# A change to a kernel

A Trainium2 kernel in raw Bass. Each change is traced through the code before it is run; then its result is given, and at the end why.

## The inputs

From the reference program:

~~~python
D_MODEL = 1024
BATCH = 1
SEQ = 512
DEPTH = 2
CHUNK = 64
N_META = 16
D_FF = 2816
N_BRANCH = 3
BRANCH_W = 512
RW_HEADS = 8
RW_HEAD = 64
RW_LORA_W = 64
RW_LORA_A = 64
RW_LORA_G = 128
RW_COLS = 3 * BRANCH_W + RW_LORA_W + RW_LORA_A + RW_LORA_G
RW_GN_EPS = 64e-5
ML_HEADS = 4
ML_HEAD = 128
ML_CONV = 4
ML_CHUNK = 64
ML_COLS = 4 * BRANCH_W + 2 * ML_HEADS
DSA_HEADS = 8
DSA_HEAD = 64
DSA_LATENT = 128
IDX_HEADS = 8
IDX_HEAD = 64
TOPK_MAX = 256
QBLOCK = 128
DSA_COLS = BRANCH_W + DSA_LATENT + IDX_HEADS * IDX_HEAD + IDX_HEAD + IDX_HEADS
GATE_COLS = N_BRANCH * D_MODEL
N_IN = RW_COLS + ML_COLS + DSA_COLS + GATE_COLS
NORM_EPS = 1e-6
kernel_name = "hybrid_rwkv7_mlstm_dsa_macaron_encoder"
_drawn_inputs = setup_inputs
def setup_inputs(seed: int = 0) -> dict:
    key = jax.random.key(seed)
    ks = iter(jax.random.split(key, 32))
    f32 = jnp.float32
    def nrm(shape, scale):
        return jax.random.normal(next(ks), shape, f32) * scale
    return {
        "x": nrm((BATCH, SEQ, D_MODEL), 1.0),
        "meta_tokens": nrm((N_META, D_MODEL), 1.0),
        "norm_gain": 1.0 + nrm((DEPTH, 6, D_MODEL), 0.02),
        "ffn_w_in": nrm((DEPTH, 2, D_MODEL, 2 * D_FF), D_MODEL ** -0.5),
        "ffn_w_out": nrm((DEPTH, 2, D_FF, D_MODEL), D_FF ** -0.5),
        "w_in": nrm((DEPTH, D_MODEL, N_IN), D_MODEL ** -0.5),
        "rw_mu": jax.random.uniform(next(ks), (DEPTH, RW_COLS), f32),
        "rw_w0": jnp.linspace(-6.5, -1.5, BRANCH_W, dtype=f32) + nrm((DEPTH, BRANCH_W), 0.1),
        "rw_w_up": nrm((DEPTH, RW_LORA_W, BRANCH_W), RW_LORA_W ** -0.5),
        "rw_a0": nrm((DEPTH, BRANCH_W), 0.1),
        "rw_a_up": nrm((DEPTH, RW_LORA_A, BRANCH_W), RW_LORA_A ** -0.5),
        "rw_g_up": nrm((DEPTH, RW_LORA_G, BRANCH_W), RW_LORA_G ** -0.5),
        "rw_k_k": 0.85 + nrm((DEPTH, BRANCH_W), 0.02),
        "rw_k_a": 1.0 + nrm((DEPTH, BRANCH_W), 0.02),
        "rw_r_k": nrm((DEPTH, RW_HEADS, RW_HEAD), 0.1),
        "rw_gn_gain": 1.0 + nrm((DEPTH, BRANCH_W), 0.02),
        "rw_gn_bias": nrm((DEPTH, BRANCH_W), 0.02),
        "ml_conv_w": nrm((DEPTH, ML_CONV, 2 * BRANCH_W), ML_CONV ** -0.5),
        "ml_conv_b": nrm((DEPTH, 2 * BRANCH_W), 0.02),
        "ml_i_bias": nrm((DEPTH, ML_HEADS), 0.1),
        "ml_f_bias": jnp.linspace(3.0, 6.0, ML_HEADS, dtype=f32) + nrm((DEPTH, ML_HEADS), 0.1),
        "ml_norm_gain": 1.0 + nrm((DEPTH, BRANCH_W), 0.02),
        "dsa_kv_norm": 1.0 + nrm((DEPTH, DSA_LATENT), 0.02),
        "dsa_w_uk": nrm((DEPTH, DSA_HEADS, DSA_HEAD, DSA_LATENT), DSA_HEAD ** -0.5),
        "dsa_w_uv": nrm((DEPTH, DSA_HEADS, DSA_LATENT, DSA_HEAD), DSA_LATENT ** -0.5),
        "w_branch": nrm((DEPTH, N_BRANCH, BRANCH_W, D_MODEL), BRANCH_W ** -0.5),
        "w_out": nrm((DEPTH, D_MODEL, D_MODEL), D_MODEL ** -0.5),
    }
def setup_inputs(seed=0):
    import zlib
    import numpy as np
    out = dict(_drawn_inputs(seed))
    spreads = {}
    factors = {'rw_k_k': 3.073,
     'rw_gn_gain': 2.938,
     'ml_conv_b': 2.812,
     'ml_i_bias': 64.0,
     'ml_norm_gain': 2.836,
     'dsa_kv_norm': 3.766}
    for name, (base, spread) in spreads.items():
        noise = np.random.default_rng([zlib.crc32(name.encode()), seed]).standard_normal(out[name].shape)
        drawn = base * np.exp(spread * noise) if base else spread * noise
        out[name] = __import__('jax').numpy.asarray(drawn.astype(out[name].dtype))
    for name, factor in factors.items():
        out[name] = (out[name] * factor).astype(out[name].dtype)
    return out
~~~

## The kernel

This version passes the check below. Parts that the changes do not touch are left out, as marked.

~~~python
import math
from contextlib import ExitStack
import numpy as np
import concourse.bass as bass
from concourse import mybir
F32 = mybir.dt.float32
F32R = mybir.dt.float32r
ALU = mybir.AluOpType
ACT = mybir.ActivationFunctionType
AX = mybir.AxisListType.X
ds = bass.ds
P = 128
D_MODEL, SEQ, N_META, DEPTH, D_FF = 1024, 512, 16, 2, 2816
# ... lines 14 to 26 left out
CH = 64
NG = -(-T // CH)
# ... lines 29 to 39 left out
EARLY = 4
# ... lines 41 to 52 left out
class Chain:
# ... lines 54 to 62 left out
    def leave(self, count):
        assert self.n - self.start == self.per, (self.n - self.start, self.per)
        self.n = self.start + count * self.per
        self.base = 0
def build_program(nc, x, meta_tokens, norm_gain, ffn_w_in, ffn_w_out, w_in, rw_mu, rw_w0, rw_w_up,
# ... lines 68 to 71 left out
    with ctx:
# ... lines 73 to 77 left out
        def S(name):
            if name not in named:
                if len(named) == len(signals):
                    signals.append(sem(f"signal{len(signals)}"))
                named[name] = signals[len(named)]
            return named[name]
# ... lines 84 to 86 left out
        PS = ctx.enter_context(nc.psum_tensor("PS", [P, 8, 512], F32))
# ... lines 88 to 93 left out
        ones = sb(ctx, "ones", [P, P])
        half_ones = sb(ctx, "half_ones", [P, P])
        masks = sb(ctx, "masks", [P, 6, 64])
        eye2 = sb(ctx, "eye2", [P, 64])
        sel = sb(ctx, "sel", [P, 4, P])
        prm = sb(ctx, "prm", [P, G_END])
        rs = sb(ctx, "rs", [P, T])
        dve_own, act_own, pool_own, pe_own = sem("dve_own"), sem("act_own"), sem("pool_own"), sem("pe_own")
        landed = [sem(f"weights_landed{i}") for i in range(4)]
        tile_done = sem("tile_done")
        act_evac, dve_evac = sem("act_evac"), sem("dve_evac")
        loaded, loaded2, stored = sem("loaded"), sem("loaded2"), sem("stored")
        ev = {n: sem(n) for n in (
            "pe_to_act", "pe_to_dve", "act_to_pe", "act_to_dve", "dve_to_pe", "dve_to_act",
            "pool_to_dve", "pool_to_pe", "dve_to_pool", "act_to_pool", "pool_to_act")}
        def exact(dst, wh, wl, xh, xl, first, final):
            nc.tensor.matmul(dst, wh, xh, start=first, stop=False)
            nc.tensor.matmul(dst, wh, xl, start=False, stop=False)
            return nc.tensor.matmul(dst, wl, xh, start=False, stop=final)
        def of_high(dst, wh, wl, xh, first):
            nc.tensor.matmul(dst, wh, xh, start=first, stop=False)
            nc.tensor.matmul(dst, wl, xh, start=False, stop=False)
        def of_low(dst, wh, xl, final):
            return nc.tensor.matmul(dst, wh, xl, start=False, stop=final)
        def clear():
            with nc.Block() as block:
                @block.sync
                def _(sp):
                    numbers = [s.num for s in sems]
# ... lines 123 to 130 stand in the diff
            return last
        def token_sums_out(rq, nw, a, b, op0, op1):
            c = 4 * nw * (len(ST_) - 1)
            n = ST_[-1][1]
            nc.vector.tensor_scalar(rq[:, 0:c], PS[:, 0, 0:c], a, b, op0, op1)
            return nc.vector.tensor_scalar(rq[0:n, c:c + 4 * nw], PS[0:n, 0, c:c + 4 * nw], a, b, op0, op1)
        def token_spread(lhs, m):
            for j, (t0, n) in enumerate(ST_):
                last = nc.tensor.matmul(spread(m)[:, t0:t0 + n], lhs(j)[0:n], ident[0:n, 0:n], start=True, stop=True)
            return last
        def token_square_sums(bank, src, first, last):
            for j, (t0, n) in enumerate(ST_):
                ins = nc.tensor.matmul(PS[0:n, bank, 64 * j:64 * j + 64], src[:, t0:t0 + n], ones[:, 0:64],
                                       start=first and j == 0, stop=last, skip_group_check=True)
            return ins
        def early_sums(pe):
            pe.wait_ge(S("out_put"), KD - 1)
            pe.wait_ge(S("added"), KD - 2)
            token_square_sums(POST_BANK, ssq[:, 2], True, False)
        def spread(m):
            return PS[:, 2 * m:2 * m + 2].rearrange("p a n -> p (a n)")[:, 0:T]
        def halves(ap):
            return ap.rearrange("p (a n) -> p a n", a=2)
        class Params:
            def __init__(self, st):
                self.pa = sb(st, "pa", [P, P])
                self.pb = sb(st, "pb", [P, P])
            def load(self, sp, l):
# ... lines 159 to 165 left out
                for src in (rw_mu, rw_w0, rw_a0, rw_k_k, rw_k_a, None, rw_gn_gain, rw_gn_bias,
                            ml_norm_gain, dsa_kv_norm):
                    if src is None:
# ... lines 169 to 172 left out
                    n = src.shape[-1] // P
                    sp.dma_start(pb[at:at + n, :], src[ds(l, 1)].rearrange("a (k p) -> (a k) p", p=P)
# ... lines 175 to 177 left out
            def turn(self, pe, bank):
                pe.wait_ge(S("params_come"), 13 * 16)
                nc.tensor.transpose(bank[:, 0:G_MU], self.pa[0:G_MU, :], ident[0:G_MU, 0:G_MU])
                n = G_END - G_MU
                nc.tensor.transpose(bank[:, G_MU:G_END], self.pb[0:n, :], ident[0:n, 0:n]
                                    ).then_inc(S("params_turned"), 1)
            def out(self, v, bank):
                v.wait_ge(S("params_turned"), 1)
                nc.vector.tensor_copy(prm[:], bank[:, 0:G_END]).then_inc(S("params"), 1)
        def phase_start(st):
            xt = sb(st, "xt", [P, 5, D_MODEL])
            firstp = Params(st)
            with nc.Block() as block:
# ... lines 191 to 197 left out
                def _(g):
# ... lines 199 to 203 left out
                    g.memset(ones[:], 1.0).then_inc(S("ones_set"), 1)
# ... lines 205 to 211 left out
                    for kind, (value, step, base, blocks) in enumerate((
# ... lines 213 to 215 left out
                        for b in (0, 64):
# ... lines 217 to 221 left out
                            if blocks == "same":
# ... lines 223 to 226 left out
                            if blocks == "below":
# ... lines 228 to 259 left out
        class Lead:
            def __init__(self, st, ring, pre, banks, later):
# ... lines 262 to 264 left out
                self.bank = banks[0]
# ... lines 266 to 272 left out
            def scalar(self, act, between=None):
                nc.scalar.activation(self.rq[:, 0], ones[:, 0:8], ACT.Sqrt).then_inc(S("table"), 1)
# ... lines 275 to 279 left out
                for k in range(KD):
# ... lines 281 to 285 left out
                    nc.scalar.activation(self.ring[k % 2], h[:, k], ACT.Square).then_inc(S("squares"), 1)
# ... lines 287 to 305 left out
            def occupy(self, pe, count):
                for _ in range(count):
                    nc.tensor.matmul(self.idle, ones[:], ones[:], start=True, stop=True)
            def tensor_post(self, pe):
                token_square_sums(POST_BANK, ssq[:, 1], False, True).then_inc(S("summed"), 1)
                self.occupy(pe, 4)
                self.spread_out(pe, 0)
                self.occupy(pe, 12 if self.later else 8 if self.pre is not None else 0)
            def tensor_square(self, pe, k):
                pe.wait_ge(S("squares"), k + 1)
                if not self.later:
                    token_square_sums(self.bank, self.ring[k % 2], k == 0, k == KD - 1).then_inc(S("h_summed"), 1)
                    self.occupy(pe, 1 if k < KD - 1 else 4)
                    return
                for a in range(2):
                    last = nc.tensor.matmul(self.wide_sums[:, a], ones[:], self.ring[k % 2][:, a * H2:(a + 1) * H2],
                                            start=k == 0, stop=k == KD - 1)
                last.then_inc(S("h_summed"), 1)
            def factor(self, v, own, x):
# ... lines 325 to 327 left out
                sums = PS[:, self.bank if x else POST_BANK]
# ... lines 329 to 374 left out
        def phase_post_norm(st):
            lead = Lead(st, None, None, (4, 6, 0), False)
            with nc.Block() as block:
                @block.scalar
                def _(act):
                    lead.scalar(act)
                @block.tensor
                def _(pe):
                    lead.tensor_post(pe)
                @block.vector
                def _(v):
                    lead.vector(v)
# ... lines 387 to 414 left out
        def phase_ffn(hh, hl, l, which, pre, gain, cut):
            with ExitStack() as st:
# ... lines 417 to 428 left out
                lead = Lead(st, [hid[:, 0], hid[:, 1]], pre, (6, 4, 0), True)
                nextp = Params(st) if which and l + 1 < DEPTH else None
                with nc.Block() as block:
                    @block.sync
                    def _(sp):
                        def load(n, r, src):
                            sp.wait_ge(S("split"), n + 1)
                            sp.sem_inc(S("asked"), 1)
                            sp.dma_start(W[:, r, 0:src.shape[1]], src).then_inc(landed[r], 16)
# ... lines 438 to 440 left out
                        if nextp:
                            nextp.load(sp, l + 1)
# ... lines 443 to 463 left out
                    def _(pe):
# ... lines 465 to 478 left out
                        lead.tensor_post(pe)
                        for k in range(KD):
                            pe.wait_ge(S("u_high"), k + 1)
                            j, tiles = k % 4, [(s, a, cut.span(a)) for s in range(2) for a in range(cut.a)]
                            for s, a, half in tiles:
# ... lines 484 to 488 left out
                            for s, a, half in tiles:
                                n = 2 * (k // 4) + s
                                last = of_low(PS[:, 2 * s + a, 0:cut.n], WH[:, n, j], ul[:, k, half], k == KD - 1)
                                if j == 3 and a == cut.a - 1:
                                    last.then_inc(S("unit_done"), 1)
                            lead.tensor_square(pe, k)
                        pe.sem_inc(dve_evac, 4)
                        tile(0, 2)
                        pe.wait_ge(S("sums_read"), 1)
                        tile(0, 3)
                        with pe.Fori(1, NI) as i:
                            for s in range(4):
                                tile(i, s)
                        for u in range(NOUT):
                            m, (k0, nk) = u // len(PARTS), PARTS[u % len(PARTS)]
                            pe.wait_ge(S("split"), NIN + u + 1 + R)
                            if k0 == 0:
                                if m < 4:
                                    pe.wait_ge(dve_evac, 2 * KF + m + 1)
                                else:
                                    pe.wait_ge(S("out_put"), m - 3)
                            for k in range(k0, k0 + nk):
                                if m == 0 and (k % 4 == 0 or k == KF - 1):
                                    pe.wait_ge(S("hidden_low"), k + 1 if k >= KF - 2 else min(k + 4, KF - 2))
                                for a in range(cut.a):
                                    half = cut.span(a)
                                    last = exact(PS[:, 2 * (m % 4) + a, 0:cut.n], WH[:, u % R, k - k0], WL[:, u % R, k - k0],
                                                 hh[:, k, half], hl[:, k, half], k == 0, k == KF - 1)
                            last.then_inc(S("unit_done"), 1)
                        if nextp:
# ... lines 519 to 525 stand in the diff
                        def high(n, turn, r, nk):
                            act.wait_ge(landed[r], 16 * turn + 16)
                            act.wait_ge(S("unit_done"), n + 1)
                            act.sem_inc(S("act_passed"), 1)
                            nc.scalar.activation(WH[:, r, 0:nk], W[:, r, 0:nk], ACT.Copy).then_inc(S("high"), 1)
                        def silu(i, j):
                            act.wait_ge(S("gate_out"), 2 * i + j + 1)
                            nc.scalar.activation(sg[:, j, cut.t0:T], sg[:, j, cut.t0:T], ACT.Silu).then_inc(act_evac, 1)
                        def first_high(act, k):
                            for n in {None: (0, 1), 0: (2,), 1: (3,), 5: (4,), 6: (5,), 7: (6,)}.get(k, ()):
                                high(n, n // R, n % R, 4)
                        lead.scalar(act, first_high)
                        high(7, 1, 3, 4)
                        silu(0, 0)
                        with act.Fori(1, NI) as i:
                            for s in range(4):
                                for q in range(2):
                                    high(8 * i + 2 * s + q, 2 * i + (2 * s + q) // R, (2 * s + q) % R, 4)
                                if s == 0:
                                    silu(i - 1, 1)
                                if s == 2:
                                    silu(i, 0)
                        for u in range(NOUT):
                            n = NIN + u
                            high(n, n // R, u % R, PARTS[u % len(PARTS)][1])
                            if u == 0:
                                silu(NI - 1, 1)
                            if u >= 9 and u % 6 == 3:
                                out.put(act, u // 6 - 1, R + NIN + u - 3)
                        out.put(act, KD - 1, R + NIN + NOUT)
                    @block.vector
                    def _(v):
                        lead.vector(v)
# ... lines 559 to 585 left out
                        if nextp:
                            v.wait_ge(S("gs"), 1)
                            nextp.out(v, PS[:, 0])
# ... lines 589 to 592 left out
        def phase_merge(gates, vg, y0, y_of, mh, ml, ring, l, gain, cut, st):
# ... lines 594 to 615 left out
            NG = 2 * KD - EARLY
            done = S("unit_done")
            out = Out(st, gain, 1.0, done, cut)
            with nc.Block() as block:
                @block.sync
                def _(sp):
                    for u, (kind, s, m, k0) in enumerate(units):
# ... lines 623 to 626 left out
                        src = (wb[:, 4 * s:4 * s + 4, m * P:(m + 1) * P] if kind == "b" else
                               wo[:, k0:k0 + 4, m * P:(m + 1) * P] if kind == "o" else
                               wv[:, k0:k0 + 4, C_GATE + s * D_MODEL + m * P:C_GATE + s * D_MODEL + (m + 1) * P])
                        sp.dma_start(W[:, u % R], src).then_inc(landed[u % R], 16)
# ... lines 631 to 670 left out
                def _(pe):
                    for u, (kind, s, m, k0) in enumerate(units):
# ... lines 673 to 683 left out
                        else:
                            if k0 == 0:
                                if m < 2:
                                    pe.wait_ge(act_evac, NG - 1 + m)
# ... lines 688 to 703 left out
                    for _ in range(5):
                        nc.tensor.matmul(PS[:, 0, 0:P], ones[:], ones[:], start=True, stop=True)
# ... lines 706 to 767 left out
        def phase_rwkv(pj, pj_dsa, tok, y_of, l, st):
            s1, s2, s3, s4 = (sb(st, f"rw_s{i}", [P, 4, T]) for i in range(4))
# ... lines 770 to 782 left out
            per_parity = half_ones[:].rearrange("p (a b) -> p a b", b=64)[:, :, 0]
# ... lines 784 to 789 left out
            b_, p_, c_ = k_, a_, s4
# ... lines 791 to 796 left out
            lead = Lead(early, [s4[:, 0], s4[:, 1]], G_NORM + 2 * KD, (0, 2, 6), True)
# ... lines 798 to 806 left out
            with nc.Block() as block:
                @block.sync
                def _(sp):
                    for u in range(dense.RING):
                        dense.load(sp, u)
                    for dst, src in ((lora[0:64], rw_w_up), (lora[64:P], rw_a_up), (gup[:], rw_g_up)):
                        sp.dma_start(dst, src[ds(l, 1)].rearrange("a k n -> (a k) n")).then_inc(loaded, 16)
# ... lines 814 to 824 left out
                def _(v):
# ... lines 826 to 829 left out
                    lead.vector(v)
                    own(nc.vector.memset(rq[:], 1.0))
                    v.wait_ge(S("rs"), 1)
                    def scaled(i):
# ... lines 834 to 841 left out
                        bank = dense.bank[i]
                        nc.vector.tensor_tensor(halves(dst), PS[0:n, bank:bank + 2, 0:H2], halves(rs[0:n]), ALU.mult
# ... lines 844 to 865 left out
                    v.wait_ge(S("kappa_sums"), 1)
# ... lines 867 to 877 left out
                    for m in range(4):
                        own(nc.vector.tensor_scalar(s4[:, m], a_[:, m], col(G_KA, m), omka[:, m:m + 1],
                                                    ALU.mult, ALU.add))
                    own(nc.vector.tensor_tensor(k_, k_, s4[:], ALU.mult))
# ... lines 882 to 900 left out
                    for i in range(nrw + 4, dense.tiles):
                        scaled(i)
                @block.scalar
                def _(act):
# ... lines 905 to 910 left out
                    def decay(dst, src, scale):
                        nc.scalar.activation(dst, src, ACT.Exp, scale=scale).then_inc(S("decays"), 1)
# ... lines 913 to 927 left out
                    lead.scalar(act, first_high)
# ... lines 929 to 952 left out
                    nc.scalar.activation(s4[:], kh, ACT.Square).then_inc(S("kappa_squares"), 1)
# ... lines 954 to 970 left out
                def _(pe):
# ... lines 972 to 975 left out
                        for a in range(2):
                            last = nc.tensor.matmul(slot(i)[:, a], lora[b:b + 64, m * P:(m + 1) * P],
                                                    th[b:b + 64, a * H2:(a + 1) * H2], start=True, stop=True)
                        last.then_inc(S("lora"), 1)
                    def spread_out(m):
                        pe.wait_ge(S("kappa_wide"), m + 1)
                        if m >= 2:
                            pe.wait_ge(S("kappa_scaled"), m - 1)
                        for j, (t0, n) in enumerate(ST_):
                            for a0, a1, b in ((t0, min(t0 + n, H2), 0), (max(t0, H2), t0 + n, 1)):
                                if a0 < a1:
                                    last = nc.tensor.matmul(slot(m)[:, b, a0 - b * H2:a1 - b * H2], wide[0:n, m, j],
                                                            ident[0:n, a0 - t0:a1 - t0], start=True, stop=True)
                        last.then_inc(S("kappa_spread"), 1)
                    lead.tensor_post(pe)
                    dense.leading_pair(pe, lead.tensor_square)
                    dense.blocks(pe, KD)
                    pe.wait_ge(S("sums_read"), 1)
                    dense.blocks(pe, 20)
                    pe.wait_ge(S("d_out"), 4)
                    pe.wait_ge(loaded, 48)
                    pe.wait_ge(S("th"), 1)
                    for i in range(0, 8, 2):
                        lora_up(i)
                        lora_up(i + 1)
                        dense.blocks(pe, 4)
                    dense.blocks(pe, 4)
                    dense.blocks(pe, 4)
# ... lines 1004 to 1011 stand in the diff
                    pe.wait_ge(S("kappa_scaled"), 4)
                    dense.blocks(pe, KD * dense.tiles - dense.given)
            clear()
            early.close()
            rec = st.enter_context(ExitStack())
            near = sb(rec, "near", [P, 4, 2, 64])
            reach = sb(rec, "reach", [P, 2, 4, 3, 64])
            tk = sb(rec, "tk", [P, 2, 3, 4, 64])
            n2, n4, carry = (sb(rec, n, [P, 4, 2, 64]) for n in ("n2", "n4", "carry"))
            n8, za, zb, inv, below = (sb(rec, n, [P, 4, 64]) for n in ("n8", "za", "zb", "inv", "below"))
            carry2, xr, x0, x1, x2 = (sb(rec, n, [P, 4, 64]) for n in ("carry2", "xr", "x0", "x1", "x2"))
            state = sb(rec, "state", [P, 2, 4, 64])
            faded = sb(rec, "faded", [P, 4, 64])
            normed = sb(rec, "normed", [P, T])
            V, BT, CT = range(3)
            READ, WITHIN, OF_KEYS = range(3)
            LEN = [min(CH, T - g * CH) for g in range(NG)]
            at = lambda g: slice(g * CH, g * CH + LEN[g])
            rows = lambda q, n: slice(64 * q, 64 * q + n)
            PAIR = ((0, 1), (2, 3))
            near_ps = PS[:, 0].rearrange("p (m k n) -> p m k n", m=4, k=2)
            reach_ps = lambda m, k: PS[:, 2 + m // 2, 192 * (m % 2) + 64 * k:192 * (m % 2) + 64 * k + 64]
            nps = lambda m, k: PS[:, 5 + m // 2, 128 * (m % 2) + 64 * k:128 * (m % 2) + 64 * k + 64]
            quarters = lambda bank, half=0: PS[:, bank, 256 * half:256 * half + 256].rearrange("p (m n) -> p m n", m=4)
            pair_ps = lambda a: PS[:, 5 + a, 0:256].rearrange("p (m k n) -> p m k n", m=2, k=2)
            turned_ps = (quarters(0, 0), quarters(0, 1), quarters(1))
            rps, sps, yps, xps, zps = quarters(1), quarters(2), quarters(3), quarters(4), quarters(7)
            with nc.Block() as block:
# ... lines 1040 to 1045 left out
                def _(v):
                    tt = nc.vector.tensor_tensor
                    nc.vector.memset(state[:, 0], 0.0).then_inc(S("state"), 1)
                    for g in range(NG + 1):
                        p = g - 1
                        if g < NG:
# ... lines 1052 to 1078 left out
                        if g < NG:
# ... lines 1080 to 1086 left out
                        if g < NG:
# ... lines 1088 to 1090 left out
                        if g and g < NG:
# ... lines 1092 to 1094 left out
                        if g < NG:
# ... lines 1096 to 1102 left out
                def _(act):
                    copy = lambda dst, src: nc.scalar.activation(dst, src, ACT.Copy)
                    for g in range(NG + 1):
# ... lines 1106 to 1111 left out
                        if g < NG:
# ... lines 1113 to 1122 left out
                        if 0 < g <= KD:
                            act.wait_ge(S("u_scaled"), g)
                            nc.scalar.activation(normed[:], normed[:], ACT.Copy, scale=lead.gain(g - 1)
# ... lines 1126 to 1128 left out
                        if g < NG and LEN[g] == CH:
# ... lines 1130 to 1137 left out
                def _(g_):
                    for g in range(NG):
# ... lines 1140 to 1143 left out
                        if g + 1 < NG:
# ... lines 1145 to 1153 left out
                def _(pe):
                    def mm(dst, lhs, rhs, start=True, stop=True):
                        return nc.tensor.matmul(dst, lhs, rhs, start=start, stop=stop, skip_group_check=True)
# ... lines 1157 to 1206 left out
                    def squares(g):
                        n = LEN[g]
                        if g:
                            pe.wait_ge(S("carry"), 2 * g)
                        pe.wait_ge(S("near"), g + 1)
                        for a in range(2):
                            for m in PAIR[a]:
                                product(nps(m, 0), near[:, m, 0], near[:, m, 1], n, n)
                                last = product(nps(m, 1), near[:, m, 1], near[:, m, 0], n, n)
                            last.then_inc(S("squared"), 1)
# ... lines 1217 to 1239 left out
                    def turns(g):
                        pe.wait_ge(S("below"), g + 1)
                        n = LEN[g]
                        for dst, src in zip(turned_ps, (v_, s1, s3)):
                            for m in range(4):
                                for q in range(2):
                                    last = mm(dst[rows(q, n), m], src[rows(q, 64), m, at(g)], eye2[rows(q, 64)])
# ... lines 1247 to 1268 left out
                        last.then_inc(S("state_made"), 1)
                    def inverses(g):
                        pe.wait_ge(S("eighth"), g + 1)
                        pe.wait_ge(S("third_factor"), g + 1)
                        for m in range(4):
                            last = product(zps[:, m], n8[:, m], za[:, m], LEN[g], LEN[g])
                        last.then_inc(S("inverse_made"), 1)
                    def outputs(p, a):
                        n, s, u = LEN[p], p % 2, solution(p)
                        for m in PAIR[a]:
                            for q in range(2):
                                mm(yps[rows(q, 64), m, 0:n], tk[rows(q, n), s, V, m],
                                   reach[rows(q, n), s, m, OF_KEYS, 0:n], start=m == 0, stop=False)
                            for q in range(2):
                                mm(yps[rows(q, 64), m, 0:n], u[rows(q, n), m], reach[rows(q, n), s, m, WITHIN, 0:n],
                                   start=False, stop=False)
                            for q in range(2):
                                last = mm(yps[rows(q, 64), m, 0:n], state[rows(q, 64), s, m], r_[rows(q, 64), m, at(p)],
                                          start=False)
                        return last
                    def carries(g, a):
                        pe.wait_ge(S("inverse"), g + 1)
                        for m in PAIR[a]:
                            product(nps(m, 0), below[:, m], inv[:, m], CH, CH)
                            last = product(nps(m, 1), inv[:, m], below[:, m], CH, CH)
                        last.then_inc(S("carry_made"), 1)
                    def double_carries(g):
                        for a in range(2):
                            pe.wait_ge(S("carry"), 2 * g + a + 1)
# ... lines 1298 to 1303 stand in the diff
                        if makes:
                            near_grams(g)
                        if g == 0:
                            turn_small()
                        if steps:
# ... lines 1309 to 1320 stand in the diff
                            third_solution(p)
                        if makes:
                            turns(g)
# ... lines 1324 to 1331 stand in the diff
                            outputs(p, 0)
                        if whole:
                            carries(g, 0)
                        if steps:
                            outputs(p, 1).then_inc(S("y_made"), 1)
# ... lines 1337 to 1342 stand in the diff
                y = yb
                pair = lambda q: PS[:, 2 * q:2 * q + 2, 0:H2]
                B_PAIR, S_PAIR, G_PAIR = (1, 2, 1, 2), (3, 1, 3, 1), (0, 2, 0, 2)
                @block.vector
                def _(v):
                    own = Chain(v, dve_own)
                    stt = nc.vector.scalar_tensor_tensor
                    def bonus_terms(m):
                        stt(out=s2[:, m], in0=r_[:, m], scalar=col(G_RK, m), in1=c_[:, m],
                            op0=ALU.mult, op1=ALU.mult).then_inc(S("bonus_terms"), 1)
                    def bonus_out(m):
                        v.wait_ge(S("bonus"), m + 1)
                        nc.vector.tensor_tensor(halves(s1[:, m]), pair(B_PAIR[m]), halves(v_[:, m]), ALU.mult
                                                ).then_inc(S("bonus_out"), 1)
                    def scaled(m):
                        v.wait_ge(S("var_spread"), m + 1)
                        nc.vector.tensor_tensor(y[:, m], y[:, m], spread(S_PAIR[m]), ALU.mult
                                                ).then_inc(S("scaled"), 1)
                    def joined(m):
                        v.wait_ge(S("scaled"), m + 1)
                        v.wait_ge(S("bonus_out"), m + 1)
                        stt(out=y[:, m], in0=y[:, m], scalar=col(G_GG, m), in1=s1[:, m], op0=ALU.mult, op1=ALU.add
                            ).then_inc(S("joined"), 1)
                    def gated(m):
                        v.wait_ge(S("joined"), m + 1)
                        v.wait_ge(S("gates"), m + 1)
                        stt(out=halves(y[:, m]), in0=halves(y[:, m]), scalar=col(G_GB, m), in1=pair(G_PAIR[m]),
                            op0=ALU.add, op1=ALU.mult).then_inc(S("gated"), 1)
                    bonus_terms(0)
# ... lines 1372 to 1397 left out
                    act.wait_ge(S("var_recip"), 1)
                    nc.scalar.activation(rq[:], rq[:], ACT.Sqrt).then_inc(S("var_rsqrt"), 1)
                @block.tensor
                def _(pe):
                    def sums(src, weights, q, name):
                        for a in range(2):
                            last = nc.tensor.matmul(pair(q)[:, a], weights, src[:, a * H2:(a + 1) * H2],
                                                    start=True, stop=True)
                        last.then_inc(S(name), 1)
                    def squares(m):
                        pe.wait_ge(S("y_squares"), m + 1)
                        for j, (t0, n) in enumerate(ST_):
                            c = 8 * j + 2 * m
                            last = nc.tensor.matmul(PS[0:n, 0, c:c + 2], s3[:, m, t0:t0 + n], per_parity,
                                                    start=True, stop=True)
                        last.then_inc(S("sum_sq"), 1)
                    def bonus(m):
                        pe.wait_ge(S("bonus_terms"), m + 1)
                        sums(s2[:, m], half_ones[:], B_PAIR[m], "bonus")
                    def spread_out(m):
                        for j, (t0, n) in enumerate(ST_):
                            for b in range(2):
                                c = 8 * j + 2 * m + b
                                last = nc.tensor.matmul(spread(S_PAIR[m])[64 * b:64 * b + 64, t0:t0 + n],
                                                        rq[0:n, c:c + 1].broadcast_to([n, 64]), ident[0:n, 0:n],
                                                        start=True, stop=True)
                        last.then_inc(S("var_spread"), 1)
                    def gates(m):
# ... lines 1426 to 1435 stand in the diff
                    bonus(2)
                    pe.wait_ge(S("bonus_out"), 2)
                    bonus(3)
                    gates(0)
                    pe.wait_ge(S("bonus_out"), 3)
                    spread_out(1)
                    pe.wait_ge(S("bonus_out"), 4)
                    gates(1)
                    for m in (2, 3):
                        pe.wait_ge(S("scaled"), m - 1)
                        spread_out(m)
                        pe.wait_ge(S("gated"), m - 1)
                        gates(m)
        class Dense:
            UK = 4
            def __init__(self, st, wv, columns, put, banks, pair=False, ring=None, ahead=(), cut=WHOLE, size=3):
                self.RING = size
                if ring:
                    self.W, self.WH, self.WL = ring
                    self.RING = self.W.shape[1]
                else:
                    self.W = sb(st, "dW", [P, self.RING, self.UK, P])
                    self.WH = sb(st, "dW_high", [P, self.RING, self.UK, P], F32R)
                    self.WL = sb(st, "dW_low", [P, self.RING, self.UK, P], F32R)
                self.ahead, self.cut = ahead, cut
                self.wv, self.columns, self.put = wv, columns, put
                self.tiles = len(columns)
                self.bank = [banks[t % len(banks)] for t in range(self.tiles)]
                self.freed = [max([x + 1 for x in range(t) if self.bank[x] == self.bank[t]], default=0)
                              for t in range(self.tiles)]
                self.per = KD // self.UK
                self.units = self.tiles * self.per
                self.given, self.split, self.emptied, self.lowered = 0, 0, 0, 0
                self.order = [(t, k0) for t in range(self.tiles) for k0 in range(0, KD, self.UK)]
# ... lines 1470 to 1472 left out
                count = [0] * self.RING
                for u in range(self.units):
                    count[u % self.RING] += 16 * len(columns[self.order[u][0]])
                    self.arrivals.append(count[u % self.RING])
                for u in range(self.units, self.units + len(ahead)):
                    count[u % self.RING] += 16
                    self.arrivals.append(count[u % self.RING])
# ... lines 1480 to 1502 left out
            def lows(self, g, count):
                while self.lowered < min(self.units, count):
                    self.low(g, self.lowered)
                    self.lowered += 1
            def product(self, u, j):
                r, (t, k0) = u % self.RING, self.order[u]
                k = k0 + j
                bank = self.bank[t]
                m = sum(n for _, _, n in self.columns[t])
                for a in range(self.cut.a):
                    half = self.cut.span(a)
                    last = exact(PS[0:m, bank + a, 0:self.cut.n], self.WH[:, r, j, 0:m], self.WL[:, r, j, 0:m],
# ... lines 1515 to 1517 left out
            def leading_pair(self, pe, behind):
                for k in range(KD):
                    j, tiles = k % self.UK, [(t, a) for t in range(2) for a in range(2)]
                    pe.wait_ge(S("u_high"), k + 1)
                    for t, a in tiles:
# ... lines 1523 to 1525 left out
                        of_high(PS[:, self.bank[t] + a, 0:H2], self.WH[:, u, j], self.WL[:, u, j],
                                uh[:, k, a * H2:(a + 1) * H2], k == 0)
                    pe.wait_ge(S("u_low"), k + 1)
                    for t, a in tiles:
                        u = 2 * (k // self.UK) + t
                        last = of_low(PS[:, self.bank[t] + a, 0:H2], self.WH[:, u, j], ul[:, k, a * H2:(a + 1) * H2],
# ... lines 1532 to 1536 left out
            def blocks(self, pe, n):
                for i in range(self.given, self.given + n):
                    u = i // self.UK
                    t, k0 = self.order[u]
                    if i % self.UK == 0:
                        pe.wait_ge(S("d_split"), u + 1)
                        if k0 == 0 and self.freed[t]:
                            pe.wait_ge(S("d_out"), self.freed[t])
                    self.product(u, i % self.UK)
                self.given += n
            def after(self, act, given, whole=True, upto=None):
                while whole and KD * (self.emptied + 1) <= given:
                    t = self.emptied
                    act.wait_ge(S("d_unit"), self.per * (t + 1))
                    bank = self.bank[t]
                    self.put(act, t, PS[:, bank:bank + self.cut.a, 0:self.cut.n]).then_inc(S("d_out"), 1)
# ... lines 1553 to 1556 left out
        def phase_dsa(pj, tok, of_ml, y_of, l, st):
# ... lines 1558 to 1585 left out
            assert given_after[-1] == dense.tiles * KD
# ... lines 1587 to 1593 left out
            with nc.Block() as block:
# ... lines 1595 to 1604 left out
                def _(pe):
# ... lines 1606 to 1640 left out
                    def values(j, a):
# ... lines 1642 to 1646 left out
                        for m in range(j + 1):
                            k0, kn = QT[m]
                            for b in range(2):
                                hd = 2 * a + b
                                last = nc.tensor.matmul(PS[64 * b:64 * b + 64, 5, 0:n], vh[0:kn, m, 64 * hd:64 * hd + 64],
                                                        pt[0:kn, b, m, 0:n], start=m == 0, stop=m == j,
                                                        skip_group_check=True)
                        last.then_inc(S("value_made"), 1)
                    pe.wait_ge(S("ckv_squares"), 1)
                    for a in range(2):
                        last = nc.tensor.matmul(PS[:, a, 0:H2], ones[:], sq[:, a * H2:(a + 1) * H2],
# ... lines 1658 to 1669 left out
                    dense.blocks(pe, START[0])
# ... lines 1671 to 1678 left out
                    dense.blocks(pe, START[1])
                    for j, (t0, n) in enumerate(QT):
                        if j + 1 < NQ:
                            index(j, 2)
                            index(j, 3)
                            if j == 0:
                                dense.blocks(pe, START[2])
# ... lines 1686 to 1689 left out
                        for hd in range(H):
# ... lines 1691 to 1694 left out
                            dense.blocks(pe, before)
                            turn(j, hd)
                            dense.blocks(pe, between)
# ... lines 1698 to 1857 left out
        def phase_mlstm(pj, vg, tok, gates, y_of, y0, ring, l, cut, st):
# ... lines 1859 to 1863 left out
            weights = sb(st, "weights", [P, T])
            weights_of = (weights[:], rs[:])
            triangle = sb(st, "triangle", [P, P])
            dd = sb(st, "dd", [P, 3, T])
            gi, gf = weights[0:4], dd[0:4, 2]
            one4 = ones[0:4, 0:1].broadcast_to([4, T])
# ... lines 1870 to 1891 left out
            assert given[-1] + TAIL == KD * dense.tiles
# ... lines 1893 to 1908 left out
            with nc.Block() as block:
                @block.sync
                def _(sp):
                    for c, src in enumerate((ml_i_bias, ml_f_bias)):
                        sp.dma_start(ibf[:, c:c + 1], src[ds(l, 1)].rearrange("a h -> h a")).then_inc(loaded, 16)
# ... lines 1914 to 1916 left out
                def _(pe):
# ... lines 1918 to 1928 left out
                    def values(e):
# ... lines 1930 to 1936 left out
                        for j0, j1 in spans(s0):
                            last = nc.tensor.matmul(
                                value_out(hd, j0, j1), vt[0:n, i, hd * P:(hd + 1) * P], ss[0:n, e % 2, j0:j1],
                                start=i == 0, stop=i == NS - 1 or j1 == P, skip_group_check=True)
                        last.then_inc(S("summed"), 1)
                    def column_sums(dst, src, hd, name):
                        for j, (t0, n) in enumerate(ST_):
                            last = nc.tensor.matmul(dst[0:n, 4 * j + hd:4 * j + hd + 1], src[:, t0:t0 + n],
                                                    ones[:, 0:1], start=True, stop=True, skip_group_check=True)
                        last.then_inc(S(name), 1)
                    def weight_sums(hd):
                        pe.wait_ge(S("weights"), NS * (hd + 1))
# ... lines 1949 to 1952 left out
                    def occupy(count):
                        for _ in range(count):
                            nc.tensor.matmul(PS[:, 6, 0:P], ones[:], ones[:], start=True, stop=True,
                                             skip_group_check=True)
# ... lines 1957 to 1977 left out
                    occupy(10)
                    dense.blocks(pe, KD)
                    pe.wait_ge(S("gates_in"), 2)
                    dense.blocks(pe, START[0] - KD)
# ... lines 1982 to 1985 left out
                    dense.blocks(pe, START[1])
                    pe.wait_ge(S("m"), 1)
                    for hd in range(H):
# ... lines 1989 to 1998 left out
                        if hd < len(BETWEEN):
                            dense.blocks(pe, BETWEEN[hd])
                    dense.blocks(pe, START[2] - sum(BETWEEN))
# ... lines 2002 to 2009 left out
                    for e, (hd, i) in enumerate(steps):
                        if e + 1 < len(steps):
                            scores(e + 1)
                        dense.blocks(pe, PER_STEP[e])
# ... lines 2014 to 2019 left out
                    dense.blocks(pe, TAIL // 2)
                    spread_factor(0)
                    dense.blocks(pe, TAIL // 2)
# ... lines 2023 to 2026 left out
                    pe.wait_ge(S("d_out"), dense.tiles)
                    occupy(6)
# ... lines 2029 to 2046 left out
                def _(v):
# ... lines 2048 to 2107 left out
                    def both(dst, src, hd):
                        nc.vector.tensor_copy(dst[:, hd:16:4], src[:, hd:16:4])
                        own(nc.vector.tensor_copy(dst[0:rest, 16 + hd:17 + hd], src[0:rest, 16 + hd:17 + hd]))
# ... lines 2111 to 2146 left out
                    for e, (hd, i) in enumerate(steps):
# ... lines 2148 to 2157 left out
                        if i:
                            v.wait_ge(S("weighed"), e + 1)
                            v.wait_ge(S("weights"), e)
                            total = weights_of[hd % 2][0:n, s0:T]
                            tt(total, total, ss[0:n, e % 2, s0:T], ALU.add
                               ).then_inc(S("weights"), 1)
# ... lines 2164 to 2179 left out
                def _(act):
# ... lines 2181 to 2220 left out
                    def root(first, last, count):
                        act.wait_ge(S("h_recip"), count)
                        r = rq[:].rearrange("p (j h) -> p j h", h=H)[:, :, first:last]
                        nc.scalar.activation(r, r, ACT.Sqrt).then_inc(S("h_rsqrt"), 1)
                    for e, (hd, i) in enumerate(steps):
# ... lines 2226 to 2229 left out
                        if i == 1:
# ... lines 2231 to 2233 left out
                            nc.scalar.activation(weights_of[hd % 2], ss[:, (e - 1) % 2], ACT.Copy).then_inc(S("weights"), 1)
# ... lines 2235 to 2248 left out
                    dense.after(act, KD * dense.tiles)
# ... lines 2250 to 2318 left out
~~~

## The check

Each version is built for the chip and then run in the instruction-level simulator with its race detector on. The run must end, and the outputs must be finite and agree with the reference within bounds. A version can fail by a data race, a semaphore race, a deadlock, NaN or inf, wrong values, a read of memory that it has not written, or a refusal by the build. The simulator fills memory that was never written with NaN and refuses most reads of bytes that still belong to an earlier tile.

## Change 1, to the kernel above

~~~diff
--- before.py
+++ after.py
@@ -123,8 +123,8 @@
                     assert numbers == list(range(numbers[0], numbers[0] + len(numbers)))
                     sp.sem_clear(range(numbers[0], numbers[-1] + 1))
             named.clear()
-        def token_sums(src, weights, nw):
-            for m in range(4):
+        def token_sums(src, weights, nw, tiles=range(4)):
+            for m in tiles:
                 for j, (t0, n) in enumerate(ST_):
                     c = 4 * nw * j + nw * m
                     last = nc.tensor.matmul(PS[0:n, 0, c:c + nw], src(m)[:, t0:t0 + n], weights, start=True, stop=True)
@@ -519,7 +519,10 @@
                             pe.wait_ge(S("out_put"), KD - 3)
                             nextp.turn(pe, PS[:, 0])
                         early_sums(pe)
-                        if not nextp:
+                        if nextp:
+                            for _ in range(5):
+                                nc.tensor.matmul(PS[:, 1, 0:P], ones[:], ones[:], start=True, stop=True)
+                        else:
                             lead.occupy(pe, 5)
                     @block.scalar
                     def _(act):
@@ -1004,8 +1007,12 @@
                     dense.blocks(pe, 4)
                     pe.wait_ge(S("kappa_squares"), 1)
                     pe.wait_ge(S("sigmoid"), 8)
-                    token_sums(lambda m: s4[:, m], per_parity, 2).then_inc(S("kappa_sums"), 1)
-                    dense.blocks(pe, 20)
+                    for m in range(4):
+                        last = token_sums(lambda m: s4[:, m], per_parity, 2, (m,))
+                        if m < 3:
+                            dense.blocks(pe, 2)
+                    last.then_inc(S("kappa_sums"), 1)
+                    dense.blocks(pe, 14)
                     for m in range(4):
                         spread_out(m)
                         dense.blocks(pe, 8)
@@ -1298,6 +1305,10 @@
                             for m in PAIR[a]:
                                 last = product(zps[:, m], carry[:, m, 1], carry[:, m, 0], CH, CH)
                         last.then_inc(S("carry2_made"), 1)
+                    def occupy(bank, count):
+                        for _ in range(count):
+                            nc.tensor.matmul(PS[:, bank, 384:512], ones[:], ones[:], start=True, stop=True,
+                                             skip_group_check=True)
                     for g in range(NG + 1):
                         p, makes, steps = g - 1, g < NG, g > 0
                         whole, was_whole = makes and LEN[g] == CH, steps and LEN[p] == CH
@@ -1309,12 +1320,18 @@
                             read(p)
                         if makes:
                             reach_grams(g)
+                        if g == NG:
+                            occupy(0, 3)
                         if steps:
                             first_solution(p)
+                        if g == NG:
+                            occupy(0, 3)
                         if makes:
                             squares(g)
                         if was_whole:
                             second_solution(p)
+                        if g == NG - 1:
+                            occupy(7, 2)
                         if makes:
                             fourths(g)
                         if was_whole:
@@ -1324,8 +1341,12 @@
                             eighths(g)
                         if steps and makes:
                             new_state(p)
+                        if g == NG - 1:
+                            occupy(3, 3)
                         if makes:
                             inverses(g)
+                        if g == NG - 1:
+                            occupy(3, 3)
                         if steps:
                             if not was_whole:
                                 pe.wait_ge(S("x0"), g)
@@ -1337,6 +1358,7 @@
                         if whole:
                             carries(g, 1)
                             double_carries(g)
+                    occupy(0, 4)
             clear()
             rec.close()
             with nc.Block() as block:
@@ -1426,10 +1448,14 @@
                         sums(pj[:, T_G], gup[:, m * P:(m + 1) * P], G_PAIR[m], "gates")
                     for m in range(4):
                         sums(y[:, m], half_ones[:], m, "sum_y")
-                    for m in range(4):
-                        squares(m)
+                    squares(0)
+                    squares(1)
                     bonus(0)
+                    squares(2)
+                    squares(3)
                     bonus(1)
+                    for _ in range(4):
+                        nc.tensor.matmul(PS[:, 6, 0:P], ones[:], ones[:], start=True, stop=True, skip_group_check=True)
                     pe.wait_ge(S("var_rsqrt"), 1)
                     spread_out(0)
                     pe.wait_ge(S("bonus_out"), 1)
~~~

### Trace

1. The diff, hunk by hunk.
 - `token_sums` gains `tiles=range(4)`. It writes PS bank 0 at `c = 4*nw*j + nw*m`.
 - FFN tail: with `nextp`, five idle matmuls go to bank 1, columns 0:128. Otherwise `lead.occupy(pe, 5)` stays.
 - RWKV dense phase: four one-tile `token_sums` calls with 2 dense blocks between them, then 14.
 - Recurrence: `occupy(bank, count)` writes columns 384:512 of banks 0, 7 and 3 at g = NG-1 and g = NG, then bank 0 four times after the loop.
 - Output phase: `bonus(0)` moves between `squares(1)` and `squares(2)`. Four idle matmuls go to bank 6.

2. `token_sums`. Any other caller would get the default and be unchanged. With `(m,)`, the lambda's own `m` receives the loop value and reads `s4[:, m]`. The columns for nw = 2 are 8j + 2m. They are disjoint, each is a complete start/stop matmul, and nothing accumulates across calls. The name `last` is assigned on every trip, and `last.then_inc(S("kappa_sums"), 1)` sits on m = 3's final matmul. Matmuls complete in program order by the Trainium skill's TensorE page, so this one increment covers all four tiles.

3. Block count: 2 + 2 + 2 + 14 = 20, as before, so `dense.given` is the same at `spread_out(0)`. Could the interleaved blocks touch bank 0? A start flag clears bits over the whole bank, so an accumulating dense tile there would be hurt. In the old order, 20 blocks followed the increment while VectorE read bank 0, and the first six had no wait for that read. Those blocks include all six moved ones, so a bank 0 tile among them would already have collided with that read. The bank list itself is left out. A tile begun before the sums and still open would also have been cleared by the old calls.

4. Can the six blocks hang before `kappa_sums`? They need `pe.wait_ge(S("d_split"), u + 1)` for at most two or three units, and possibly `d_out`. Vector waits at `v.wait_ge(S("kappa_sums"), 1)`. If a split or an evacuation for those units were issued only behind that wait, there would be a cycle. ScalarE's highs run ahead through a ring, and in this phase the lows run on a separate engine, GpSimd. The decisive placement (929 to 970) is left out, so this stays a residual risk.

5. FFN tail, bank 1. Output tile m uses banks 2*(m%4)+a. Bank 1 was last used by m = 4. `nextp.turn` is preceded by `pe.wait_ge(S("out_put"), KD - 3)` = 5, so puts 0 to 4 are done. `early_sums` then waits for 7. No evacuation of bank 1 can be open. Vector's `nextp.out(v, PS[:, 0])` reads bank 0 only, a different bank.

6. Does bank 1 hold the kept sums of `POST_BANK`? They are continued next phase with `first=False`, so a start flag there would destroy them. The constant is left out. `early_sums` waits for only 7 puts, so the bank is not 6 or 7. No printed line makes it 1. This suspicion stays weak.

7. Recurrence layout. T = 528, so NG = 9, LEN[8] = 16, and at g = 8 `whole` is false. `near_ps` fills bank 0. `reach_ps` covers columns 0:384 of banks 2 and 3. `yps` and `zps` are columns 0:256 of banks 3 and 7. Thus 384:512 overlaps data only in bank 0, in `near_ps` and `quarters(0, 1)`.

8. Bank 0 at g = 9. `near_grams` is skipped. Bank 0 last held `turned_ps[0]` and `[1]` of g = 8. Was it copied to `tk` before the first `occupy(0, 3)`? `read(p)` stands ahead on the queue. It writes `rps = quarters(1)`, the very bank of `turned_ps[2]`, so it must wait for that turned tile to leave. Whether one wait covers the bank 0 copies is in lines left out. The solution also needs V from `tk`, which puts a `tk` wait at or before this point. The later calls write the same idle columns.

9. Bank 7 at g = 8. `occupy(7, 2)` follows `second_solution(8-1)`. LEN[7] = 64, so `double_carries(7)` had put carry2 in `zps`, and `second_solution` multiplies with `carry2`, which cannot be had before bank 7 was read. That orders the read before the write. The inverse of g = 7 was read earlier still, since `carries` waits for `S("inverse")`.

10. Bank 3 at g = 8. The first `occupy(3, 3)` follows `new_state(p)`, the second follows `inverses(g)`. Readers of the bank are the copy of `reach_ps` for m = 2, 3 and of the previous `yps`. `new_state` writes `sps`, bank 2, which also held reach data, so a reach wait precedes it. Its range over bank 3 is not printed. `outputs(p, 0)` has no wait of its own and writes bank 3 shortly afterwards.

11. Do start flags hurt accumulation in bank 3? `outputs` begins with `start=m == 0` and relies on cleared bits for m > 0. Both `occupy(3, 3)` calls precede `outputs(p, 0)`, and none stands between it and `outputs(p, 1)`. The m = 0 start clears the bank again. The set bits on columns 384:512 are never added to, so sums are intact.

12. The end: `occupy(0, 4)` is still inside the block before `clear()`. It signals nothing, and bank 0 has no reader left.

13. Output phase. `bonus(0)` writes pair 1, banks 2 and 3, last used by `sum_y` of m = 1. Previously `y_squares` >= 4 was met; now it is >= 2. Square 1 needs y[:, 1] centred, which needs pair 1 read. The wait in `squares(1)` therefore still covers it. Its source needs `bonus_terms` 1, and Vector issues `bonus_terms(0)` first, so no cycle arises. `bonus(1)` stays after all squares and uses pair 2.

14. Bank 6 is in pair 3, holding `sum_y` of m = 3. `squares(3)` has waited for `y_squares` 4, so it was read. `spread_out(0)` uses S_PAIR[0] = 3 and rewrites it with start flags on the same queue. Its reader waits for `var_spread`.

15. Operands: `ones` is [128, 128] F32, the outputs are 128 F32 columns within one bank, and the stationary and moving operands start at partition 0. All are legal.

16. No printed line yields a fault. The riskiest access is `occupy(3, 3)` against the copy of `reach_ps`, closed as far as shown by its place behind `new_state(p)`. Bank 0 at g = NG behind `read(p)` is next. Should it fail, a bank race would be the likely form. The forecast is a pass.

Verdict before the run: it passes the check (chance of passing: 77 in 100).

### Result

The version passed the check. It also gave the right result on a Trainium2 chip.

## Why change 1 passed

A near version failed with a data race:

~~~text
PsumBankConflict: PSUM bank conflict (core 0): DVE READ(PS) and the earlier PE WRITE(PS) both use PSUM bank 0, partitions 0-31, and nothing orders them: the earlier instruction is PE instruction #13299 and engine DVE is only synchronized with PE instructions through #13289.
Prior Instruction I-17236 :  PE Matmult out=[dt.float32@PS_set:[[4096, 128], [1, 128]]] in=[dt.float32@ones_1_set:[[128, 128], [1, 128]], dt.float32@ones_1_set:[[128, 128], [1, 128]]] start_tensor_calc=True stop_tensor_calc=True tile_size=(128, 128) tile_position=(0, 0) 
[cut]
~~~

From that version to this one:

~~~diff
--- before.py
+++ after.py
@@ -520,5 +520,9 @@
                             nextp.turn(pe, PS[:, 0])
                         early_sums(pe)
-                        lead.occupy(pe, 5)
+                        if nextp:
+                            for _ in range(5):
+                                nc.tensor.matmul(PS[:, 1, 0:P], ones[:], ones[:], start=True, stop=True)
+                        else:
+                            lead.occupy(pe, 5)
                     @block.scalar
                     def _(act):
~~~

The riskiest spot is the end of the FFN phase when `nextp` is set. There `nextp.turn(pe, PS[:, 0])` puts the turned parameters in bank 0, and VectorE copies them out with `nextp.out(v, PS[:, 0])`. That copy waits for `params_turned`, raised by the last transpose. Nothing makes the later matmuls on the PE queue wait for the copy.

The near version ran `lead.occupy(pe, 5)` there too. The message names a DVE read of PS and PE #13299, a `ones` by `ones` matmul in bank 0, with DVE synchronized only through #13289. Five `early_sums` matmuls (528 tokens in tiles of 128) plus five idle ones make ten, so #13289 is likely the second transpose and #13299 the last idle matmul; the message does not name the read's instruction.

Now `PS[:, 1, 0:P]` takes the idle writes. Bank 1 was last evacuated with output tile 4, and `pe.wait_ge(S("out_put"), KD - 3)`, that is 5, covers it. `early_sums` then waits for 7. Without `nextp` there is no parameter copy, so the old call may stay. The rule that two engines on one bank and quadrant need an order comes from the message and from the Trainium skill's PSUM page.

The trace in hindsight. The forecast was right. Step 5 decided it: bank 1 is free after five puts, and the copy reads only bank 0. Step 3 (dense bank list), step 4 (placement of the splits), step 6 (`POST_BANK`), step 8 (copies into `tk`), step 9 (that `second_solution` uses `carry2`), step 10 (reach wait before `new_state`), step 12 (last reader of bank 0) and steps 13 and 14 (what `y_squares` waits for) rested on left-out lines or inference. The pass settles in the simulator only their outcome: no cycle before `kappa_sums`, and no unordered access in banks 0, 2, 3, 6 and 7. It does not show which wait gives each order. The right result on the chip also speaks against a clobbered sum in `POST_BANK`, for the runs made.

To carry over. When idle matmuls are added behind a transpose or result that another engine still copies out, check that their bank is not the one being read, and that a wait already passed on the PE queue covers the last reader of the bank they write.
